# A change to a kernel

A Trainium2 kernel in Tile. Each change is traced through the code before it is run; then its result is given, and at the end why.

## The inputs

From the reference program:

~~~python
D_MODEL = 1024
BATCH = 1
SEQ = 256
DEPTH = 2
N_MIXERS = 2
N_CONV_LAYERS = (DEPTH + 1) // 2
N_ATTN_LAYERS = DEPTH // 2
N_HEADS = 16
HEAD_DIM = D_MODEL // N_HEADS
MOBA_BLOCK = 256
MOBA_TOP_K = 3
Q_CHUNK = 64
CONV_WIDTH = 31
D_FF = 4 * D_MODEL
N_MOD = 6
EPS = 1e-6
kernel_name = "hybrid_conv_moba_adaln_trunk"
_drawn_inputs = setup_inputs
def setup_inputs(seed: int = 0) -> dict:
    key = jax.random.key(seed)
    ks = iter(jax.random.split(key, 32))
    nrm = lambda shape, s: jax.random.normal(next(ks), shape, jnp.float32) * s
    D = D_MODEL
    return {
        "x": nrm((BATCH, SEQ, D), 1.0),
        "c": nrm((BATCH, D), 1.0),
        "ada_w": nrm((DEPTH, D, N_MOD * D), 0.5 * D ** -0.5),
        "ada_b": nrm((DEPTH, N_MOD * D), 0.02),
        "mix_norm_g": 1.0 + nrm((DEPTH, D), 0.1),
        "mlp_norm_g": 1.0 + nrm((DEPTH, D), 0.1),
        "conv_w_in": nrm((N_CONV_LAYERS, D, 2 * D), D ** -0.5),
        "conv_b_in": nrm((N_CONV_LAYERS, 2 * D), 0.02),
        "conv_dw": nrm((N_CONV_LAYERS, CONV_WIDTH, D), CONV_WIDTH ** -0.5),
        "conv_dw_b": nrm((N_CONV_LAYERS, D), 0.02),
        "conv_ln_g": 1.0 + nrm((N_CONV_LAYERS, D), 0.1),
        "conv_ln_b": nrm((N_CONV_LAYERS, D), 0.02),
        "conv_w_out": nrm((N_CONV_LAYERS, D, D), D ** -0.5),
        "conv_b_out": nrm((N_CONV_LAYERS, D), 0.02),
        "attn_w_qkv": nrm((N_ATTN_LAYERS, D, 3 * D), D ** -0.5),
        "attn_q_norm_g": 1.0 + nrm((N_ATTN_LAYERS, HEAD_DIM), 0.1),
        "attn_k_norm_g": 1.0 + nrm((N_ATTN_LAYERS, HEAD_DIM), 0.1),
        "attn_w_o": nrm((N_ATTN_LAYERS, D, D), D ** -0.5),
        "mlp_w1": nrm((DEPTH, D, D_FF), D ** -0.5),
        "mlp_w2": nrm((DEPTH, D_FF, D), D_FF ** -0.5),
    }
def setup_inputs(seed=0):
    import zlib
    import numpy as np
    out = dict(_drawn_inputs(seed))
    spreads = {}
    factors = {'conv_b_in': 8.0,
     'conv_dw_b': 7.632,
     'conv_ln_b': 8.0,
     'conv_b_out': 8.0,
     'attn_q_norm_g': 8.0,
     'attn_k_norm_g': 6.435}
    for name, (base, spread) in spreads.items():
        noise = np.random.default_rng([zlib.crc32(name.encode()), seed]).standard_normal(out[name].shape)
        drawn = base * np.exp(spread * noise) if base else spread * noise
        out[name] = __import__('jax').numpy.asarray(drawn.astype(out[name].dtype))
    for name, factor in factors.items():
        out[name] = (out[name] * factor).astype(out[name].dtype)
    return out
~~~

## The kernel

This version passes the check below. Lines that stand in the diff are not repeated here, as marked.

~~~python
from contextlib import ExitStack
import concourse.bass as bass
import concourse.tile as tile
from concourse import mybir
from concourse.masks import make_identity
from concourse._compat import with_exitstack
F32 = mybir.dt.float32
F32R = mybir.dt.float32r
I32 = mybir.dt.int32
AF = mybir.ActivationFunctionType
OP = mybir.AluOpType
AX = mybir.AxisListType
P = 128
S = 256
D = 1024
KT = D // P
FF = 4096
H = 16
DH = 64
TAPS = 31
# ... lines 21 to 27 stand in the diff
    nc = tc.nc
    sy, act, dve, pool, pe = nc.sync, nc.scalar, nc.vector, nc.gpsimd, nc.tensor
    const = ctx.enter_context(tc.tile_pool(name="const", bufs=1))
    wp = ctx.enter_context(tc.tile_pool(name="wp", bufs=3))
# ... lines 32 to 90 stand in the diff
    dve.memset(onesD, 1.0 / D)
    hsel = const.tile([P, 2], F32, name="hsel")
    dve.memset(hsel, 0.0)
    for h in range(2):
        dve.memset(hsel[h * DH:(h + 1) * DH, h:h + 1], 1.0 / DH)
    sel = const.tile([P, 32], F32, name="sel")
# ... lines 97 to 109 stand in the diff
    gm = const.tile([P, 2, 2, KT], F32, name="gm")
    def rsqrt(v, n):
        y = small.tile([P, 16], F32, name="rsq_y", tag="rsq_y")[:, :n]
        t = small.tile([P, 16], F32, name="rsq_t", tag="rsq_t")[:, :n]
        i = small.tile([P, 16], I32, name="rsq_i", tag="rsq_i")[:, :n]
        dve.tensor_scalar(i, v.bitcast(I32), 1, None, op0=OP.logical_shift_right)
        dve.tensor_scalar(y.bitcast(I32), i, -1.0, float(0x5F3759DF), op0=OP.mult, op1=OP.add)
        for _ in range(3):
            dve.tensor_mul(t, y, y)
# ... lines 119 to 246 stand in the diff
        wh, wl = split(r)
        for j in range(2):
            i = 2 * kp + j
            h = cp.tile([P, S], F32, name="h", bufs=3)
            dve.tensor_scalar(h, xnT[:, i, :], gm[:, 0, 0, i:i + 1], mod[:, 0, 0, i:i + 1], op0=OP.mult, op1=OP.add)
            act.copy(xh[:, i, :S], h)
# ... lines 253 to 267 stand in the diff
            for a in range(2):
                o = 256 * k + P * a
# ... lines 270 to 283 stand in the diff
    for n, i in enumerate(order):
        dve.tensor_sub(vT[:, i, :], vT[:, i, :], mps[:, :S])
        sq = cp.tile([P, S], F32, name="sq", bufs=3)
        act.activation(sq, vT[:, i, :], AF.Square)
        for t in range(2):
            pe.matmul(vps[:, t:t + 1], sq[:, t * P:(t + 1) * P], onesD[:, 0:1], start=(n == 0 and t == 0),
                      stop=(n == KT - 1), skip_group_check=True)
    vv = small.tile([P, 2], F32, name="vv")
    dve.tensor_scalar(vv, vps[:, :2], EPS, None, op0=OP.add)
    rl = rsqrt(vv, 2)
# ... lines 294 to 302 stand in the diff
    for i in range(KT):
        dve.tensor_mul(vT[:, i, :], vT[:, i, :], rps[:, :S])
        act.activation(vT[:, i, :], vT[:, i, :], AF.Silu, bias=V("ln_b", i), scale=V("ln_g", i))
        dve.tensor_copy(yh[:, i, :], vT[:, i, :])
        dve.tensor_sub(yl[:, i, :], vT[:, i, :], yh[:, i, :].bitcast(F32))
    def norm_prep(l, m, i, acc):
        if i == 0:
            act.activation(acc, xT[:, i, :], AF.Square)
        else:
            q = work.tile([P, S], F32, name="nsq")
            act.activation(q, xT[:, i, :], AF.Square)
            dve.tensor_add(acc, acc, q)
        g = gm[:, l, m, i:i + 1]
        act.activation(xh[:, i, :S], xT[:, i, :], AF.Copy, scale=g)
        dve.scalar_tensor_tensor(xl[:, i, :S], xT[:, i, :], g, xh[:, i, :S].bitcast(F32), op0=OP.mult, op1=OP.subtract)
    def norm_shift(l, v):
        sh = mod[:, l, v, :]
        act.copy(xh[:, :, S], sh)
        dve.tensor_sub(xl[:, :, S], sh, xh[:, :, S].bitcast(F32))
    def norm_scale(acc):
        ps = aux("nss")
        for t in range(2):
            pe.matmul(ps[:, t:t + 1], acc[:, t * P:(t + 1) * P], onesD[:, 0:1], start=True, stop=True)
        v = small.tile([P, 2], F32, name="nv")
        dve.tensor_scalar(v, ps[:, :2], EPS, None, op0=OP.add)
        r = rsqrt(v, 2)
        ps = aux("nrs")
# ... lines 330 to 366 stand in the diff
                    for k in range(KT):
# ... lines 368 to 397 stand in the diff
                                             op0=OP.mult, op1=OP.add)
                    if l == 0:
                        norm_prep(1, 0, n, acc)
                if l == 1:
                    po = aux("ot")
                    for j in range(2):
                        for t in range(2):
                            pe.transpose(po[:, t * 256 + j * P:t * 256 + (j + 1) * P],
                                         xT[:, 2 * b + j, t * P:(t + 1) * P], ident)
                    o = mp.tile([P, 512], F32, name="ot", bufs=2)
                    act.copy(o, po)
                    sy.dma_start(out[0, :, b * 256:(b + 1) * 256].rearrange("(t p) n -> p t n", p=P),
# ... lines 410 to 422 stand in the diff
        pool.iota(dist[:, 128:384], pattern=[[1, 256]], base=-128, channel_multiplier=-1,
                  allow_small_or_imprecise_dtypes=True)
# ... lines 425 to 492 stand in the diff
                        o = 256 * k + P * j
                        mm3(ps[:, :NE], wh[:, o:o + P], wl[:, o:o + P], xh[:, k, :], xl[:, k, :],
                            start=(k == 0), stop=(k == KT - 1))
# ... lines 496 to 505 stand in the diff
_OUTS = [((1, 256, 1024), "float32")]
def kernel(**inputs):
    import numpy as np
    import concourse.bacc as bacc
    from concourse.bass_utils import run_bass_kernel_spmd
    nc = bacc.Bacc("TRN2", target_bir_lowering=False, num_devices=1)
    arrays, args = {}, []
    for name in _INS:
        a = np.ascontiguousarray(inputs[name])
        arrays[f"in_{name}_dram"] = a
        args.append(nc.dram_tensor(f"in_{name}_dram", a.shape, mybir.dt.from_np(a.dtype), kind="ExternalInput").ap())
    for i, (shape, dtype) in enumerate(_OUTS):
        args.append(nc.dram_tensor(f"out_{i}_dram", shape, mybir.dt.from_np(np.dtype(dtype)), kind="ExternalOutput").ap())
    with tile.TileContext(nc) as tc:
        trunk(tc, *args)
    r = run_bass_kernel_spmd(nc, [arrays], core_ids=[0])
    return r.results[0]["out_0_dram"]
~~~

## The check

Each version is built for the chip and then run in the instruction-level simulator with its race detector on. The run must end, and the outputs must be finite and agree with the reference within bounds. A version can fail by a data race, a semaphore race, a deadlock, NaN or inf, wrong values, a read of memory that it has not written, or a refusal by the build. The simulator fills memory that was never written with NaN and refuses most reads of bytes that still belong to an earlier tile. Tile gives a tile its slot at its first write; tiles of one tag take their slots in the order in which the code first writes them, while other ready work may be reordered; a deadlock over slots is found when the kernel is built. The race detector takes semaphore waits and drains, with what follows from them, as order. Queue order serves between TensorE's matmuls and transposes, except in the row-tile case below; on another engine it does not order a compute instruction's write after an earlier compute instruction's read, whatever the distance. It also counts as data races, when nothing orders them, two engines on one PSUM bank and 32-partition quadrant, reads included; two matmuls from different row tiles of one tiling mode into one bank and quadrant; and two Pool instructions in which different Q7 cores both read or both write the same 16 partitions, the cores being counted from each operand's start partition. A wait on an engine's compute instruction covers its earlier compute instructions. Most reads of SBUF or PSUM bytes last written under another tensor's name are refused, padding included.

## Change 1, to the kernel above

~~~diff
--- before.py
+++ after.py
@@ -21,7 +21,7 @@
 EPS = 1e-6
 NE = S + 2
 POOL_KT = 3
-PE_CONV = (2, 3, 4, 5, 6, 7)
+PE_CONV = (3, 4, 5, 6, 7)
 @with_exitstack
 def trunk(ctx, tc, x, c, ada_w, ada_b, mix_g, mlp_g, w_in, b_in, dw, dw_b, ln_g, ln_b, w_out, b_out,
           w_qkv, qn_g, kn_g, w_o, w1, w2, out):
@@ -32,59 +32,56 @@
     work = ctx.enter_context(tc.tile_pool(name="work", bufs=3))
     small = ctx.enter_context(tc.tile_pool(name="small", bufs=4))
     mmp = ctx.enter_context(tc.tile_pool(name="mmp", bufs=4, space=bass.MemoryType.PSUM))
-    axp = ctx.enter_context(tc.tile_pool(name="axp", bufs=4, space=bass.MemoryType.PSUM))
+    axp = ctx.enter_context(tc.tile_pool(name="axp", bufs=3, space=bass.MemoryType.PSUM))
     dram = ctx.enter_context(tc.tile_pool(name="dram", bufs=2, space=bass.MemoryType.DRAM))
     def aux(name):
         return axp.tile([P, 512], F32, name=name, tag="ax")
+    def aux1(name):
+        return axp.tile([P, 512], F32, name=name, tag="a1", bufs=1)
     def mm_bank(name):
         return mmp.tile([P, 512], F32, name=name, tag="mm")
     cctx = ExitStack()
     cp = cctx.enter_context(tc.tile_pool(name="conv", bufs=1))
     sctx = ExitStack()
     sp = sctx.enter_context(tc.tile_pool(name="start", bufs=1))
-    xt = sp.tile([P, 2, D], F32, name="xt")
-    sy.dma_start(xt, x[0].rearrange("(t p) d -> p t d", p=P))
-    rows = const.tile([P, P], F32, name="rows")
-    VEC = {}
-    at = 0
-    def put(name, ap, n):
-        nonlocal at
-        act.dma_start(rows[at:at + n, :], ap)
-        VEC[name] = at
-        at += n
-    put("c", c[0].rearrange("(n p) -> n p", p=P), 8)
-    put("mix", mix_g.rearrange("l (n p) -> (l n) p", p=P), 16)
-    put("mlp", mlp_g.rearrange("l (n p) -> (l n) p", p=P), 16)
-    put("b_in", b_in[0].rearrange("(n p) -> n p", p=P), 16)
-    put("dw_b", dw_b[0].rearrange("(n p) -> n p", p=P), 8)
-    put("ln_g", ln_g[0].rearrange("(n p) -> n p", p=P), 8)
-    put("ln_b", ln_b[0].rearrange("(n p) -> n p", p=P), 8)
-    put("b_out", b_out[0].rearrange("(n p) -> n p", p=P), 8)
-    for nm, ap in (("qn", qn_g), ("kn", kn_g)):
-        VEC[nm] = at
-        for h in range(2):
-            act.dma_start(rows[at:at + 1, h * DH:(h + 1) * DH], ap)
-        at += 1
-    nrow = at
-    brow = const.tile([96, P], F32, name="brow")
-    act.dma_start(brow, ada_b.rearrange("l (n p) -> (l n) p", p=P))
     ident = const.tile([P, P], F32, name="ident")
     make_identity(nc, ident)
-    vec = const.tile([P, nrow], F32, name="vec")
-    pv = aux("pv")
-    pe.transpose(pv[:, :nrow], rows[:nrow, :], ident[:nrow, :nrow])
-    dve.tensor_copy(vec, pv[:, :nrow])
+    VEC, cols = {}, {}
+    def v128(ap):
+        return ap.rearrange("l (n p) -> (l n) p", p=P)
+    def stage(name, parts):
+        rows = sp.tile([P, P], F32, name=name + "r")
+        at = 0
+        for nm, ap, n in parts:
+            if ap.shape[-1] == P:
+                act.dma_start(rows[at:at + n, :], ap)
+            else:
+                for h in range(2):
+                    act.dma_start(rows[at:at + 1, h * DH:(h + 1) * DH], ap)
+            VEC[nm] = (name, at)
+            at += n
+        return rows[:at]
+    def stage_t(name, rows):
+        n = rows.shape[0]
+        ps = aux1("vt")
+        pe.transpose(ps[:, :n], rows, ident[:n, :n])
+        cols[name] = const.tile([P, n], F32, name=name)
+        dve.tensor_copy(cols[name], ps[:, :n])
     def V(name, i=0, n=1):
-        return vec[:, VEC[name] + i:VEC[name] + i + n]
+        t, at = VEC[name]
+        return cols[t][:, at + i:at + i + n]
+    rows_a = stage("va", [("c", v128(c), 8)])
+    warm = small.tile([P, 1], F32, name="warm")
+    dve.memset(warm, 0.0)
+    act.activation(warm, warm, AF.Sigmoid)
+    rows_b = stage("vb", [("mix", v128(mix_g), 16), ("adab", v128(ada_b), 96)])
     cond = const.tile([P, KT, 32], F32, name="cond")
     dve.memset(cond, 0.0)
+    stage_t("va", rows_a)
     csig = small.tile([P, KT], F32, name="csig")
     act.activation(csig, V("c", 0, KT), AF.Sigmoid)
     dve.tensor_mul(cond[:, :, 0], V("c", 0, KT), csig)
-    adab = const.tile([P, 96], F32, name="adab")
-    pb = aux("pb")
-    pe.transpose(pb[:, :96], brow, ident[:96, :96])
-    dve.tensor_copy(adab, pb[:, :96])
+    stage_t("vb", rows_b)
     ones1 = const.tile([P, 1], F32, name="ones1")
     dve.memset(ones1, 1.0)
     onesD = const.tile([P, P], F32, name="onesD")
@@ -97,13 +94,11 @@
     dve.tensor_add(sel, ident[:, 0:32], ident[:, 32:64])
     dve.tensor_add(sel, sel, ident[:, 64:96])
     dve.tensor_add(sel, sel, ident[:, 96:128])
-    gqk = const.tile([P, 1], F32, name="gqk")
-    dve.scalar_tensor_tensor(gqk, V("qn"), DH ** -0.5, V("kn"), op0=OP.mult, op1=OP.mult)
     xT = const.tile([P, KT, S], F32, name="xT")
     xh = const.tile([P, KT, NE], F32R, name="xh")
     xl = const.tile([P, KT, NE], F32R, name="xl")
-    pool.memset(xh.bitcast(F32), 0.0)
-    pool.memset(xl.bitcast(F32), 0.0)
+    pool.memset(xh[:, :, S:].bitcast(F32), 0.0)
+    pool.memset(xl[:, :, S:].bitcast(F32), 0.0)
     rs_ext = const.tile([P, NE], F32, name="rs_ext")
     dve.memset(rs_ext, 1.0)
     mod = const.tile([P, 2, 6, KT], F32, name="mod")
@@ -119,128 +114,145 @@
             dve.scalar_tensor_tensor(t, t, -0.5, v, op0=OP.mult, op1=OP.mult)
             dve.scalar_tensor_tensor(y, t, 1.5, y, op0=OP.add, op1=OP.mult)
         return y
+    def raw():
+        return wp.tile([P, 2048], F32, name="raw", bufs=5)
     def load(src):
-        r = wp.tile([P, 2048], F32, name="raw", bufs=5)
+        r = raw()
         sy.dma_start(r, src)
         return r
-    def split(r):
+    def split(r, pool_kt=POOL_KT):
         wh = wp.tile([P, 2048], F32R, name="wh")
         wl = wp.tile([P, 2048], F32R, name="wl")
         act.copy(wh, r)
-        m = 256 * (8 - POOL_KT)
+        m = 256 * (8 - pool_kt)
         dve.tensor_sub(wl[:, :m], r[:, :m], wh[:, :m].bitcast(F32))
         pool.tensor_tensor(wl[:, m:], r[:, m:], wh[:, m:].bitcast(F32), op=OP.subtract)
         return wh, wl
     def wview(w, a):
         return w.rearrange("p (a b) -> p a b", a=a)
+    def kmajor(src):
+        return src.rearrange("(k p) n -> p k n", p=P)
     def mm3(ps, wh, wl, ah, al, start, stop, **kw):
         pe.matmul(ps, wh, ah, start=start, stop=False, **kw)
         pe.matmul(ps, wh, al, start=False, stop=False, **kw)
         pe.matmul(ps, wl, ah, start=False, stop=stop, **kw)
-    def ada_cols(ps, l, col):
-        r = load(ada_w[l, :, col:col + 256].rearrange("(k p) n -> p k n", p=P))
-        rv = wview(r, KT)
-        for k in range(KT):
-            g = k % 4
-            pe.matmul(ps[32 * g:32 * g + 32, :], cond[:, k, :], rv[:, k, :], start=(k < 4), stop=(k >= 4),
-                      tile_position=(0, 32 * g), skip_group_check=True)
-    def ada_part(l, vs, i0):
-        ps = aux("ada")
-        for n, v in enumerate(vs):
-            ada_cols(ps[:, 256 * n:256 * n + 256], l, v * D + (i0 + (2 * n if len(set(vs)) == 1 else 0)) * P)
-        rs = work.tile([P, 512], F32, name="ada_s", bufs=2)
-        act.copy(rs, ps)
-        return rs
     def ada_finish(l, v, i0, rs):
         n = rs.shape[1] // P
-        ps = aux("adac")
+        ps = aux1("adac")
         for i in range(n):
             pe.matmul(ps[:, i:i + 1], rs[:, i * P:(i + 1) * P], ones1, start=True, stop=True)
         m = mod[:, l, v, i0:i0 + n]
-        dve.tensor_add(m, ps[:, :n], adab[:, 48 * l + 8 * v + i0:48 * l + 8 * v + i0 + n])
+        dve.tensor_add(m, ps[:, :n], V("adab", 48 * l + 8 * v + i0, n))
         if v in (1, 4):
             g = V("mix" if v == 1 else "mlp", 8 * l + i0, n)
             dve.scalar_tensor_tensor(gm[:, l, v // 4, i0:i0 + n], m, 1.0, g, op0=OP.add, op1=OP.mult)
-    def ada_half(l, v, half):
-        rs = ada_part(l, (v, v), 4 * half)
-        ada_finish(l, v, 4 * half, rs)
-    ssq = small.tile([P, 2], F32, name="ssq0")
-    junk = sp.tile([P, D], F32, name="junk")
-    for t in range(2):
-        act.activation(junk, xt[:, t], AF.Square, accum_out=ssq[:, t:t + 1])
-    v0 = small.tile([P, 2], F32, name="v0")
-    dve.tensor_scalar(v0, ssq, 1.0 / D, EPS, op0=OP.mult, op1=OP.add)
-    r0 = rsqrt(v0, 2)
-    xn = sp.tile([P, 2, D], F32, name="xn")
-    for t in range(2):
-        dve.tensor_scalar(xn[:, t], xt[:, t], r0[:, t:t + 1], None, op0=OP.mult)
+    def ada_pe(l, parts):
+        ps = aux("ada")
+        for n, (v, q) in enumerate(parts):
+            r = wview(load(kmajor(ada_w[l, :, v * D + q * 256:v * D + (q + 1) * 256])), KT)
+            for k in range(KT):
+                g = k % 4
+                pe.matmul(ps[32 * g:32 * g + 32, 256 * n:256 * n + 256], cond[:, k, :], r[:, k, :], start=(k < 4),
+                          stop=(k >= 4), tile_position=(0, 32 * g), skip_group_check=True)
+        rs = work.tile([P, 512], F32, name="ada_s", bufs=2)
+        act.copy(rs, ps)
+        for n, (v, q) in enumerate(parts):
+            ada_finish(l, v, 2 * q, rs[:, 256 * n:256 * n + 256])
+    dve_acc = {}
+    def ada_dve(l, v, q):
+        r = wview(load(kmajor(ada_w[l, :, v * D + q * 256:v * D + (q + 1) * 256])), KT)
+        if q % 2 == 0:
+            dve_acc[l, v] = work.tile([P, 512], F32, name="ada_a", bufs=2)
+        a = dve_acc[l, v][:, 256 * (q % 2):256 * (q % 2) + 256]
+        dve.tensor_scalar(a, r[:, 0, :], cond[:, 0, 0:1], None, op0=OP.mult)
+        for k in range(1, KT):
+            dve.scalar_tensor_tensor(a, r[:, k, :], cond[:, k, 0:1], a, op0=OP.mult, op1=OP.add)
+        if q % 2 == 1:
+            ada_finish(l, v, 2 * (q - 1), dve_acc[l, v])
     xnT = cp.tile([P, KT, S], F32, name="xnT")
-    for i in range(0, KT, 2):
-        for src, dst, cpy in ((xn, xnT, act.copy), (xt, xT, dve.tensor_copy)):
+    dq = cp.tile([P, KT, 32], F32, name="dq")
+    dwT = cp.tile([P, KT, TAPS], F32, name="dwT")
+    vT = cp.tile([P, KT, S], F32, name="vT")
+    def start_x():
+        xt = sp.tile([P, 2, D], F32, name="xt")
+        sy.dma_start(xt, x[0].rearrange("(t p) d -> p t d", p=P))
+        ssq = small.tile([P, 2], F32, name="ssq0")
+        junk = sp.tile([P, D], F32, name="junk")
+        for t in range(2):
+            act.activation(junk, xt[:, t], AF.Square, accum_out=ssq[:, t:t + 1])
+        v0 = small.tile([P, 2], F32, name="v0")
+        dve.tensor_scalar(v0, ssq, 1.0 / D, EPS, op0=OP.mult, op1=OP.add)
+        r0 = rsqrt(v0, 2)
+        for i in range(0, KT, 2):
             ps = aux("xtp")
             for j in range(2):
                 for t in range(2):
-                    pe.transpose(ps[:, j * S + t * P:j * S + (t + 1) * P],
-                                 src[:, t, (i + j) * P:(i + j + 1) * P], ident)
-            cpy(dst[:, i:i + 2, :].rearrange("p a b -> p (a b)"), ps)
-    Dr = sp.tile([32, KT, P], F32, name="Dr")
-    pool.memset(Dr, 0.0)
-    for g in range(4):
-        for j in range(4):
-            n = 8 if j < 3 else 7
-            pool.dma_start(Dr[8 * g:8 * g + n, :, 32 * j:32 * j + 32],
-                           dw[0, j:j + 4 * (n - 1) + 1:4, :].rearrange("q (i c) -> q i c", c=P)[:, :, 32 * g:32 * g + 32])
-    dwn = 8 - len(PE_CONV)
-    dwr = sp.tile([TAPS, D], F32, name="dwr")
-    pool.dma_start(dwr, dw[0])
-    dq = cp.tile([P, KT, 32], F32, name="dq")
-    ps = aux("dqp")
-    for i in range(KT):
-        pe.matmul(ps[:, 32 * i:32 * i + 32], Dr[:, i, :], ident[:32, :32], start=True, stop=True)
-    dve.tensor_copy(dq.rearrange("p a b -> p (a b)"), ps[:, :256])
-    dwT = cp.tile([P, KT, TAPS], F32, name="dwT")
-    ps = aux("dwp")
-    for i in range(KT):
-        pe.transpose(ps[:, TAPS * i:TAPS * (i + 1)], dwr[:, i * P:(i + 1) * P], ident[:TAPS, :TAPS])
-    dve.tensor_copy(dwT.rearrange("p a b -> p (a b)"), ps[:, :KT * TAPS])
-    vT = cp.tile([P, KT, S], F32, name="vT")
-    mean_ps = [None]
-    nconv = [0]
+                    pe.transpose(ps[:, j * S + t * P:j * S + (t + 1) * P], xt[:, t, (i + j) * P:(i + j + 1) * P], ident)
+            act.copy(xT[:, i:i + 2, :].rearrange("p a b -> p (a b)"), ps)
+        ps = aux("r0b")
+        for t in range(2):
+            pe.transpose(ps[:, t * P:(t + 1) * P], r0[:, t:t + 1].to_broadcast([P, P]), ident)
+        for i in range(KT):
+            dve.tensor_mul(xnT[:, i, :], xT[:, i, :], ps[:, :S])
+    def conv_consts():
+        Dr = sp.tile([32, KT, P], F32, name="Dr")
+        pool.memset(Dr, 0.0)
+        for g in range(4):
+            for j in range(4):
+                n = 8 if j < 3 else 7
+                src = dw[0, j:j + 4 * (n - 1) + 1:4, :].rearrange("q (i c) -> q i c", c=P)
+                pool.dma_start(Dr[8 * g:8 * g + n, :, 32 * j:32 * j + 32], src[:, :, 32 * g:32 * g + 32])
+        dwr = sp.tile([TAPS, D], F32, name="dwr")
+        pool.dma_start(dwr, dw[0])
+        ps = aux1("dqp")
+        for i in range(KT):
+            pe.matmul(ps[:, 32 * i:32 * i + 32], Dr[:, i, :], ident[:32, :32], start=True, stop=True)
+        dve.tensor_copy(dq.rearrange("p a b -> p (a b)"), ps[:, :256])
+        ps = aux1("dwp")
+        for i in range(KT):
+            pe.transpose(ps[:, TAPS * i:TAPS * (i + 1)], dwr[:, i * P:(i + 1) * P], ident[:TAPS, :TAPS])
+        dve.tensor_copy(dwT.rearrange("p a b -> p (a b)"), ps[:, :KT * TAPS])
+    UT = {}
     def conv_tile(i, psa, psg):
         sg = cp.tile([P, S], F32, name="sg", bufs=3)
         act.activation(sg, psg, AF.Sigmoid, bias=V("b_in", 8 + i))
-        u = cp.tile([P, 288], F32, name="u", bufs=3)
+        if i in PE_CONV:
+            u = cp.tile([P, 288], F32, name="u", bufs=3)
+        else:
+            u = cp.tile([P, 288], F32, name=f"u{i}")
         pool.memset(u[:, 0:TAPS - 1], 0.0)
         dve.scalar_tensor_tensor(u[:, TAPS - 1:TAPS - 1 + S], psa, V("b_in", i), sg, op0=OP.add, op1=OP.mult)
-        v = vT[:, i, :]
-        if i in PE_CONV:
-            du = dram.tile([P, 288], F32, name="du")
-            sy.dma_start(du[:, :286], u[:, :286])
-            G = cp.tile([P, 4, 284], F32, name="G", bufs=2)
-            for j in range(4):
-                w = 284 if j < 3 else 283
-                sy.dma_start(G[32 * j:32 * j + 32, :, :w], du.rearrange("(g c) x -> c g x", g=4)[:, :, j:j + w])
-            W = cp.tile([P, 4, 8, 32], F32, name="W", bufs=2)
-            pool.tensor_tensor(W, dq[:, i].rearrange("p (g q) -> p g q", g=4)[:, :, :, None].to_broadcast([P, 4, 8, 32]),
-                               sel[:, None, None, :].to_broadcast([P, 4, 8, 32]), op=OP.mult)
-            pool.memset(G[96:128, :, 283:284], 0.0)
-            ps = aux("cv")
-            for q in range(8):
-                for g in range(4):
-                    pe.matmul(ps[32 * g:32 * g + 32, :S], W[:, g, q, :], G[:, g, 4 * q:4 * q + S],
-                              start=(q == 0), stop=(q == 7), tile_position=(0, 32 * g))
-            act.activation(v, ps[:, :S], AF.Identity, bias=V("dw_b", i))
-        else:
-            dve.tensor_scalar(v, u[:, 0:S], dwT[:, i, 0:1], V("dw_b", i), op0=OP.mult, op1=OP.add)
-            for t in range(1, TAPS):
-                dve.scalar_tensor_tensor(v, u[:, t:t + S], dwT[:, i, t:t + 1], v, op0=OP.mult, op1=OP.add)
-    sctx.close()
+        if i not in PE_CONV:
+            UT[i] = u
+            return
+        du = dram.tile([P, 288], F32, name="du")
+        sy.dma_start(du[:, :286], u[:, :286])
+        G = cp.tile([P, 4, 284], F32, name="G", bufs=2)
+        pool.memset(G[96:128, :, 283:284], 0.0)
+        for j in range(4):
+            w = 284 if j < 3 else 283
+            sy.dma_start(G[32 * j:32 * j + 32, :, :w], du.rearrange("(g c) x -> c g x", g=4)[:, :, j:j + w])
+        W = cp.tile([P, 4, 8, 32], F32, name="W", bufs=2)
+        pool.tensor_tensor(W, dq[:, i].rearrange("p (g q) -> p g q", g=4)[:, :, :, None].to_broadcast([P, 4, 8, 32]),
+                           sel[:, None, None, :].to_broadcast([P, 4, 8, 32]), op=OP.mult)
+        ps = aux("cv")
+        for q in range(8):
+            for g in range(4):
+                pe.matmul(ps[32 * g:32 * g + 32, :S], W[:, g, q, :], G[:, g, 4 * q:4 * q + S],
+                          start=(q == 0), stop=(q == 7), tile_position=(0, 32 * g))
+        act.activation(vT[:, i, :], ps[:, :S], AF.Identity, bias=V("dw_b", i))
+    def conv_dve(i):
+        u, v = UT[i], vT[:, i, :]
+        dve.tensor_scalar(v, u[:, 0:S], dwT[:, i, 0:1], V("dw_b", i), op0=OP.mult, op1=OP.add)
+        for t in range(1, TAPS):
+            dve.scalar_tensor_tensor(v, u[:, t:t + S], dwT[:, i, t:t + 1], v, op0=OP.mult, op1=OP.add)
     banks = [mm_bank("ci") for _ in range(4)]
+    half = [b[:, j * S:(j + 1) * S] for b in banks for j in range(2)]
     for kp in range(4):
-        rs = ada_part(0, (1, 0), 2 * kp)
-        ada_finish(0, 1, 2 * kp, rs[:, 0:256])
-        ada_finish(0, 0, 2 * kp, rs[:, 256:512])
-        r = wp.tile([P, 2048], F32, name="raw", bufs=5)
+        ada_pe(0, ((1, kp), (0, kp)))
+        if kp == 0:
+            start_x()
+        r = raw()
         for j in range(2):
             sy.dma_start(r[:, 1024 * j:1024 * j + 1024].rearrange("p (a n) -> p a n", a=2),
                          w_in[0, (2 * kp + j) * P:(2 * kp + j + 1) * P, :].rearrange("p (a n) -> p a n", a=2)[:, :, :512])
@@ -253,15 +265,23 @@
             dve.tensor_sub(xl[:, i, :S], h, xh[:, i, :S].bitcast(F32))
             for n in range(8):
                 o = 1024 * j + n * P
-                mm3(banks[n // 2][:, (n % 2) * S:(n % 2 + 1) * S], wh[:, o:o + P], wl[:, o:o + P],
-                    xh[:, i, :S], xl[:, i, :S], start=(i == 0 and n % 2 == 0), stop=(i == KT - 1), skip_group_check=True)
+                mm3(half[n], wh[:, o:o + P], wl[:, o:o + P], xh[:, i, :S], xl[:, i, :S],
+                    start=(i == 0 and n % 2 == 0), stop=(i == KT - 1), skip_group_check=True)
+    conv_consts()
+    rows_c = stage("vc", [("b_in", v128(b_in), 16), ("dw_b", v128(dw_b), 8), ("ln_g", v128(ln_g), 8),
+                          ("ln_b", v128(ln_b), 8), ("b_out", v128(b_out), 8), ("mlp", v128(mlp_g), 16),
+                          ("qn", qn_g, 1), ("kn", kn_g, 1)])
+    stage_t("vc", rows_c)
+    sctx.close()
+    gqk = const.tile([P, 1], F32, name="gqk")
+    dve.scalar_tensor_tensor(gqk, V("qn"), DH ** -0.5, V("kn"), op0=OP.mult, op1=OP.mult)
     for i in range(4):
-        conv_tile(i, banks[i // 2][:, (i % 2) * S:(i % 2 + 1) * S], banks[2 + i // 2][:, (i % 2) * S:(i % 2 + 1) * S])
+        conv_tile(i, half[i], half[4 + i])
     for i in range(4, 8):
-        r = wp.tile([P, 2048], F32, name="raw", bufs=5)
+        r = raw()
         for a in range(2):
             sy.dma_start(r.rearrange("p (k a n) -> p k a n", k=KT, a=2)[:, :, a, :],
-                         w_in[0, :, a * D + i * P:a * D + (i + 1) * P].rearrange("(k p) n -> p k n", p=P))
+                         kmajor(w_in[0, :, a * D + i * P:a * D + (i + 1) * P]))
         wh, wl = split(r)
         ps = mm_bank("ci")
         for k in range(KT):
@@ -270,14 +290,17 @@
                 mm3(ps[:, a * S:(a + 1) * S], wh[:, o:o + P], wl[:, o:o + P], xh[:, k, :S], xl[:, k, :S],
                     start=(k == 0 and a == 0), stop=(k == KT - 1), skip_group_check=True)
         conv_tile(i, ps[:, 0:S], ps[:, S:2 * S])
-        if i >= 6:
-            ada_half(0, 2, i - 6)
+    for n in range(2):
+        ada_pe(0, ((2, 2 * n), (2, 2 * n + 1)))
     gb = const.tile([P, KT], F32, name="gb")
     dve.tensor_mul(gb, mod[:, 0, 2, :], V("b_out", 0, 8))
     for i in range(KT):
         dve.tensor_scalar(xT[:, i, :], xT[:, i, :], gb[:, i:i + 1], None, op0=OP.add)
+    for i in range(KT):
+        if i not in PE_CONV:
+            conv_dve(i)
+    order = list(PE_CONV) + [i for i in range(KT) if i not in PE_CONV]
     mps = aux("mean")
-    order = [i for i in range(KT)]
     for n, i in enumerate(order):
         pe.matmul(mps[:, :S], onesD, vT[:, i, :], start=(n == 0), stop=(n == KT - 1))
     vps = aux("var")
@@ -294,9 +317,6 @@
     rps = aux("rps")
     for t in range(2):
         pe.transpose(rps[:, t * P:(t + 1) * P], rl[:, t:t + 1].to_broadcast([P, P]), ident)
-    for v in (4, 3, 5):
-        for hf in range(2):
-            ada_half(0, v, hf)
     lp = cctx.enter_context(tc.tile_pool(name="lnout", bufs=1))
     yh = lp.tile([P, KT, S], F32R, name="yh")
     yl = lp.tile([P, KT, S], F32R, name="yl")
@@ -330,37 +350,40 @@
         for t in range(2):
             pe.transpose(ps[:, t * P:(t + 1) * P], r[:, t:t + 1].to_broadcast([P, P]), ident)
         dve.tensor_copy(rs_ext[:, :S], ps[:, :S])
-    def kouter(src, ah, al, gate, l, m):
+    def kouter(src, ah, al, gate, l, m, between=None):
         banks = [mm_bank("ko") for _ in range(4)]
+        o8 = [b[:, j * S:(j + 1) * S] for b in banks for j in range(2)]
         for kp in range(4):
-            r = load(src[2 * kp * P:(2 * kp + 2) * P, :].rearrange("(k p) n -> p k n", p=P))
-            wh, wl = split(r)
+            wh, wl = split(load(kmajor(src[2 * kp * P:(2 * kp + 2) * P, :])))
             for j in range(2):
                 i = 2 * kp + j
                 for n in range(8):
                     o = 1024 * j + n * P
-                    mm3(banks[n // 2][:, (n % 2) * S:(n % 2 + 1) * S], wh[:, o:o + P], wl[:, o:o + P],
-                        ah[:, i, :], al[:, i, :], start=(i == 0 and n % 2 == 0), stop=(i == KT - 1), skip_group_check=True)
+                    mm3(o8[n], wh[:, o:o + P], wl[:, o:o + P], ah[:, i, :], al[:, i, :],
+                        start=(i == 0 and n % 2 == 0), stop=(i == KT - 1), skip_group_check=True)
+        if between:
+            between()
         acc = work.tile([P, S], F32, name="acc", bufs=2)
         norm_shift(l, 3)
         for n in range(KT):
-            dve.scalar_tensor_tensor(xT[:, n, :], banks[n // 2][:, (n % 2) * S:(n % 2 + 1) * S],
-                                     gate[:, n:n + 1], xT[:, n, :], op0=OP.mult, op1=OP.add)
+            dve.scalar_tensor_tensor(xT[:, n, :], o8[n], gate[:, n:n + 1], xT[:, n, :], op0=OP.mult, op1=OP.add)
             norm_prep(l, m, n, acc)
         norm_scale(acc)
-    kouter(w_out[0], yh, yl, mod[:, 0, 2, :], 0, 1)
+    def ada_late():
+        for v in (4, 3):
+            for n in range(2):
+                ada_pe(0, ((v, 2 * n), (v, 2 * n + 1)))
+    kouter(w_out[0], yh, yl, mod[:, 0, 2, :], 0, 1, ada_late)
     cctx.close()
-    def scaled(ps, pl):
-        t = pl.tile([P, NE], F32, name="tx", bufs=4)
-        dve.tensor_mul(t, ps[:, :NE], rs_ext)
-        return t
-    def mlp(l, ada):
+    def mlp(l, slots):
+        def fill():
+            for f in slots.pop(0) if slots else ():
+                f()
         with tc.tile_pool(name=f"mlp{l}", bufs=1) as mp:
             sh = mp.tile([P, FF // P, S], F32R, name="sh")
             sl = mp.tile([P, FF // P, S], F32R, name="sl")
             for b in range(FF // 256):
-                r = load(w1[l, :, b * 256:(b + 1) * 256].rearrange("(k p) n -> p k n", p=P))
-                wh, wl = split(r)
+                wh, wl = split(load(kmajor(w1[l, :, b * 256:(b + 1) * 256])))
                 for j in range(2):
                     f = 2 * b + j
                     ps = mm_bank("m1")
@@ -368,30 +391,28 @@
                         o = 256 * k + P * j
                         mm3(ps[:, :NE], wh[:, o:o + P], wl[:, o:o + P], xh[:, k, :], xl[:, k, :],
                             start=(k == 0), stop=(k == KT - 1))
-                    t = scaled(ps, mp)
+                    t = mp.tile([P, NE], F32, name="tx", bufs=4)
+                    dve.tensor_mul(t, ps[:, :NE], rs_ext)
                     s = mp.tile([P, S], F32, name="s2", bufs=4)
                     act.activation(s, t[:, :S], AF.Relu, bias=t[:, S:S + 1])
                     act.activation(s, s, AF.Square)
                     dve.tensor_copy(sh[:, f, :], s)
                     dve.tensor_sub(sl[:, f, :], s, sh[:, f, :].bitcast(F32))
-                if ada:
-                    ada.pop(0)()
+                fill()
             acc = work.tile([P, S], F32, name="acc", bufs=2)
             if l == 0:
                 norm_shift(1, 0)
             for b in range(D // 256):
                 ps = mm_bank("m2")
                 for kc in range(4):
-                    r = load(w2[l, kc * D:(kc + 1) * D, b * 256:(b + 1) * 256].rearrange("(k p) n -> p k n", p=P))
-                    wh, wl = split(r)
+                    wh, wl = split(load(kmajor(w2[l, kc * D:(kc + 1) * D, b * 256:(b + 1) * 256])))
                     for j in range(2):
                         for k in range(KT):
                             o = 256 * k + P * j
                             kk = kc * KT + k
                             mm3(ps[:, j * S:(j + 1) * S], wh[:, o:o + P], wl[:, o:o + P], sh[:, kk, :], sl[:, kk, :],
                                 start=(kk == 0 and j == 0), stop=(kk == FF // P - 1), skip_group_check=True)
-                    if ada and kc < 3:
-                        ada.pop(0)()
+                    fill()
                 for j in range(2):
                     n = 2 * b + j
                     dve.scalar_tensor_tensor(xT[:, n, :], ps[:, j * S:(j + 1) * S], mod[:, l, 5, n:n + 1], xT[:, n, :],
@@ -410,13 +431,12 @@
                                  o.rearrange("p (t n) -> p t n", t=2))
             if l == 0:
                 norm_scale(acc)
-            while ada:
-                ada.pop(0)()
-    later = []
-    for v in (1, 0, 2, 4, 3, 5):
-        for hf in range(2):
-            later.append(lambda v=v, hf=hf: ada_half(1, v, hf))
-    mlp(0, later)
+    seq = [(0, 5), (1, 1), (1, 0), (1, 2), (1, 4)]
+    seq = [lambda l=l, v=v, q=q: ada_dve(l, v, q) for l, v in seq for q in range(4)]
+    slots = [[] for _ in range(32)]
+    for n, f in enumerate(seq):
+        slots[n * 30 // len(seq)].append(f)
+    mlp(0, slots)
     with tc.tile_pool(name="attn", bufs=1) as ap:
         dist = ap.tile([P, 384], F32, name="dist")
         pool.iota(dist[:, 0:128], pattern=[[1, 128]], base=0, channel_multiplier=-1, allow_small_or_imprecise_dtypes=True)
@@ -425,68 +445,87 @@
         for a, w, base in ((0, 128, 0), (128, 256, 128)):
             pool.affine_select(dist[:, a:a + w], dist[:, a:a + w], pattern=[[-1, w]], base=base, channel_multiplier=1,
                                compare_op=OP.is_ge, fill=-1e30)
+        slopes = ap.tile([P, H], F32, name="slopes")
+        for h in range(H):
+            pool.memset(slopes[:, h:h + 1], 2.0 ** (-8.0 * (h + 1) / H))
         oh = ap.tile([P, KT, S], F32R, name="oh")
         ol = ap.tile([P, KT, S], F32R, name="ol")
-        def pair(i, t, tq, tk, tv):
-            q = ap.tile([P, S], F32, name="q", bufs=2)
-            k = ap.tile([P, S], F32, name="k", bufs=2)
-            v = ap.tile([P, S], F32, name="v", bufs=2)
+        qt = (slice(0, 128), slice(128, 384))
+        def heads4(b, tx):
+            q = [ap.tile([P, S], F32, name="q", bufs=4) for _ in range(2)]
+            k = [ap.tile([P, S], F32, name="k", bufs=4) for _ in range(2)]
+            v = [ap.tile([P, S], F32, name="v", bufs=4) for _ in range(2)]
             st = aux("st")
-            for m, (src, dst) in enumerate(((tq, q), (tk, k))):
-                dve.tensor_scalar(dst, src[:, :S], src[:, S:S + 1], None, op0=OP.add)
-                sq = ap.tile([P, S], F32, name="asq", bufs=3)
-                act.activation(sq, dst, AF.Square)
+            for z, dst in ((0, q), (1, k)):
+                for j in range(2):
+                    t = tx[z, j]
+                    sq = ap.tile([P, S], F32, name="asq", bufs=4)
+                    act.activation(sq, t[:, :S], AF.Square, bias=t[:, S:S + 1])
+                    for tt in range(2):
+                        o = 8 * z + 4 * j + 2 * tt
+                        pe.matmul(st[:, o:o + 2], sq[:, tt * P:(tt + 1) * P], hsel, start=True, stop=True)
+                    dve.tensor_scalar(dst[j], t[:, :S], t[:, S:S + 1], None, op0=OP.add)
+            vs = small.tile([P, 16], F32, name="vs")
+            dve.tensor_scalar(vs, st[:, :16], EPS, None, op0=OP.add)
+            r = rsqrt(vs, 16)
+            rb = ap.tile([P, 8, DH], F32, name="rb", bufs=2)
+            dve.tensor_copy(rb, r[:, 8:16, None].to_broadcast([P, 8, DH]))
+            kb = aux("kb")
+            for n in range(4):
+                pe.transpose(kb[:, n * P:(n + 1) * P], rb[:, 2 * n:2 * n + 2, :].rearrange("p a b -> p (a b)"), ident)
+            for j in range(2):
+                dve.scalar_tensor_tensor(k[j], k[j], gqk, kb[:, j * S:(j + 1) * S], op0=OP.mult, op1=OP.mult)
+            pvt = aux("pvt")
+            for j in range(2):
+                t = tx[2, j]
+                dve.tensor_scalar(v[j], t[:, :S], t[:, S:S + 1], None, op0=OP.add)
                 for tt in range(2):
-                    pe.matmul(st[:, 4 * m + 2 * tt:4 * m + 2 * tt + 2], sq[:, tt * P:(tt + 1) * P], hsel, start=True, stop=True)
-            vs = small.tile([P, 8], F32, name="vs")
-            dve.tensor_scalar(vs, st[:, :8], EPS, None, op0=OP.add)
-            r = rsqrt(vs, 8)
-            rb = ap.tile([P, 4, DH], F32, name="rb", bufs=2)
-            dve.tensor_copy(rb, r[:, 4:8, None].to_broadcast([P, 4, DH]))
-            kb = aux("kb")
-            for tt in range(2):
-                pe.transpose(kb[:, tt * P:(tt + 1) * P], rb[:, 2 * tt:2 * tt + 2, :].rearrange("p a b -> p (a b)"), ident)
-            dve.scalar_tensor_tensor(k, k, gqk, kb[:, :S], op0=OP.mult, op1=OP.mult)
-            dve.tensor_scalar(v, tv[:, :S], tv[:, S:S + 1], None, op0=OP.add)
-            pvt = aux("pvt")
-            for tt in range(2):
-                pe.transpose(pvt[:, tt * P:(tt + 1) * P], v[:, tt * P:(tt + 1) * P], ident)
-            vt = ap.tile([P, 2, P], F32, name="vt", bufs=2)
-            act.copy(vt.rearrange("p a b -> p (a b)"), pvt[:, :S])
-            po = aux("po")
-            for h in range(2):
-                hs = slice(h * DH, (h + 1) * DH)
-                slope = 2.0 ** (-8.0 * (2 * i + h + 1) / H)
-                bias = ap.tile([P, 384], F32, name="bias", bufs=2)
-                act.activation(bias, dist, AF.Copy, scale=slope)
-                ss = aux("ss")
-                pe.matmul(ss[:, 0:128], q[hs, 0:128], k[hs, 0:128], start=True, stop=False, skip_group_check=True)
-                pe.matmul(ss[:, 128:384], q[hs, 128:256], k[hs, 0:256], start=False, stop=True, skip_group_check=True)
-                p = ap.tile([P, 384], F32, name="p", bufs=2)
-                mx = small.tile([P, 2], F32, name="mx")
-                sm = small.tile([P, 2], F32, name="sm")
-                for tt, a, b in ((0, 0, 128), (1, 128, 384)):
-                    dve.scalar_tensor_tensor(p[:, a:b], ss[:, a:b], r[:, 2 * tt + h:2 * tt + h + 1], bias[:, a:b],
-                                             op0=OP.mult, op1=OP.add)
-                    dve.tensor_reduce(mx[:, tt:tt + 1], p[:, a:b], axis=AX.X, op=OP.max, negate=True)
-                    act.activation(p[:, a:b], p[:, a:b], AF.Exp, bias=mx[:, tt:tt + 1], accum_out=sm[:, tt:tt + 1])
-                dve.reciprocal(sm, sm)
-                for tt, a, b in ((0, 0, 128), (1, 128, 384)):
-                    dve.tensor_scalar(p[:, a:b], p[:, a:b], sm[:, tt:tt + 1], None, op0=OP.mult)
-                pt = aux("pt")
-                for n in range(3):
-                    pe.transpose(pt[:, n * P:(n + 1) * P], p[:, n * P:(n + 1) * P], ident)
-                pT = ap.tile([P, 384], F32, name="pT", bufs=2)
-                act.copy(pT, pt[:, :384])
-                pe.matmul(po[hs, 0:256], vt[:, 0, hs], pT[:, 0:256], start=True, stop=False, skip_group_check=True)
-                pe.matmul(po[hs, 128:256], vt[:, 1, hs], pT[:, 256:384], start=False, stop=True, skip_group_check=True)
-            act.copy(oh[:, i, :], po[:, :S])
-            dve.tensor_sub(ol[:, i, :], po[:, :S], oh[:, i, :].bitcast(F32))
+                    pe.transpose(pvt[:, (2 * j + tt) * P:(2 * j + tt + 1) * P], v[j][:, tt * P:(tt + 1) * P], ident)
+            vt = ap.tile([P, 4, P], F32, name="vt", bufs=2)
+            act.copy(vt.rearrange("p a b -> p (a b)"), pvt)
+            po = None
+            for j in range(2):
+                for h in range(2):
+                    hs = slice(h * DH, (h + 1) * DH)
+                    hd = 4 * b + 2 * j + h
+                    bias = ap.tile([P, 384], F32, name="bias", bufs=3)
+                    pool.tensor_tensor(bias, dist, slopes[:, hd:hd + 1].to_broadcast([P, 384]), op=OP.mult)
+                    ss = aux("ss")
+                    pe.matmul(ss[:, 0:128], q[j][hs, 0:128], k[j][hs, 0:128], start=True, stop=False,
+                              skip_group_check=True)
+                    pe.matmul(ss[:, 128:384], q[j][hs, 128:256], k[j][hs, 0:256], start=False, stop=True,
+                              skip_group_check=True)
+                    p = ap.tile([P, 384], F32, name="p", bufs=4)
+                    mx = small.tile([P, 2], F32, name="mx")
+                    sm = small.tile([P, 2], F32, name="sm")
+                    for tt in range(2):
+                        o = 4 * j + 2 * tt + h
+                        dve.scalar_tensor_tensor(p[:, qt[tt]], ss[:, qt[tt]], r[:, o:o + 1], bias[:, qt[tt]],
+                                                 op0=OP.mult, op1=OP.add)
+                        dve.tensor_reduce(mx[:, tt:tt + 1], p[:, qt[tt]], axis=AX.X, op=OP.max, negate=True)
+                        act.activation(p[:, qt[tt]], p[:, qt[tt]], AF.Exp, bias=mx[:, tt:tt + 1],
+                                       accum_out=sm[:, tt:tt + 1])
+                    dve.reciprocal(sm, sm)
+                    for tt in range(2):
+                        dve.tensor_scalar(p[:, qt[tt]], p[:, qt[tt]], sm[:, tt:tt + 1], None, op0=OP.mult)
+                    pt = aux("pt")
+                    for n in range(3):
+                        pe.transpose(pt[:, n * P:(n + 1) * P], p[:, n * P:(n + 1) * P], ident)
+                    pT = ap.tile([P, 384], F32, name="pT", bufs=3)
+                    act.copy(pT, pt[:, :384])
+                    if po is None:
+                        po = aux1("po")
+                    oc = po[hs, j * S:(j + 1) * S]
+                    pe.matmul(oc, vt[:, 2 * j, hs], pT[:, 0:256], start=(j == 0), stop=False, skip_group_check=True)
+                    pe.matmul(oc[:, 128:256], vt[:, 2 * j + 1, hs], pT[:, 256:384], start=False, stop=True,
+                              skip_group_check=True)
+                i = 2 * b + j
+                act.copy(oh[:, i, :], po[:, j * S:(j + 1) * S])
+                dve.tensor_sub(ol[:, i, :], po[:, j * S:(j + 1) * S], oh[:, i, :].bitcast(F32))
         for b in range(4):
             tx = {}
             for z in range(3):
-                r = load(w_qkv[0, :, z * D + b * 256:z * D + (b + 1) * 256].rearrange("(k p) n -> p k n", p=P))
-                wh, wl = split(r)
+                wh, wl = split(load(kmajor(w_qkv[0, :, z * D + b * 256:z * D + (b + 1) * 256])))
                 for j in range(2):
                     ps = mm_bank("qkv")
                     for k in range(KT):
@@ -496,10 +535,10 @@
                     t = ap.tile([P, NE], F32, name="tqkv", bufs=8)
                     dve.tensor_mul(t, ps[:, :NE], rs_ext)
                     tx[z, j] = t
-            for j in range(2):
-                pair(2 * b + j, None, tx[0, j], tx[1, j], tx[2, j])
+            heads4(b, tx)
+            ada_dve(1, 3, b)
         kouter(w_o[0], oh, ol, mod[:, 1, 2, :], 1, 1)
-    mlp(1, [])
+    mlp(1, [[lambda q=q: ada_dve(1, 5, q)] for q in range(4)])
 _INS = ["x", "c", "ada_w", "ada_b", "mix_norm_g", "mlp_norm_g", "conv_w_in", "conv_b_in", "conv_dw", "conv_dw_b",
         "conv_ln_g", "conv_ln_b", "conv_w_out", "conv_b_out", "attn_w_qkv", "attn_q_norm_g", "attn_k_norm_g",
         "attn_w_o", "mlp_w1", "mlp_w2"]
~~~

### Trace

1. Hunks in order.
 - `PE_CONV` drops tile 2, so tiles 0, 1, 2 take the DVE path.
 - `axp` goes to 3 banks of tag "ax", and `aux1` adds one bank of tag "a1".
 - Constants go through `stage`/`stage_t` into `va`, `vb`, `vc`.
 - The `xh`/`xl` memsets shrink to columns S onward.
 - `ada_pe` and `ada_dve` replace the old ada helpers. `start_x` drops `xn`. `conv_dve` is delayed and its `u{i}` kept. The mean order changes.
 - `kouter` gets `between`. `mlp` takes `slots` and `fill`.
 - Attention becomes `heads4`, with a shared `po`, `slopes` and Pool bias.

2. PSUM banks: mmp 4 + ax 3 + a1 1 = 8, which fits exactly. Does a holder of "a1" ever need a second one? `stage_t`, `adac`, `dqp` and `dwp` are each copied out before the next first write. `po` is first written in head j=0, h=0 and read out by `dve.tensor_sub(ol[:, i, :], po[...` at j=1, and `ada_dve(1, 3, b)` comes only after `heads4`. No cycle.

3. Three "ax" slots. The mean section holds `mps` and `vps`, and `rps` is the third. In `heads4`, `st` is read into `vs` before `kb` is needed, and `kb` and `pvt` are drained by `k[j]` and `vt`. Each head takes `ss` then `pt`, and `pt` waits only on `ss` and its softmax. The order of first writes can always advance.

4. `po` accumulation. For h=0, `hs` covers quadrants 0 and 1; for h=1, quadrants 2 and 3. At j=0 `start=(j == 0)` clears the bank's bits on those quadrants and writes columns 0:256; the second matmul adds on 128:256. At j=1 there is no start. Do columns 256:512 add onto stale data? Their bits were cleared at j=0 and not set since, so they overwrite, which is the rule the Trainium skill's PSUM page states. K is 128 in these matmuls, so they all use one row tile. The two `ss` matmuls of one head share a row tile, and each head takes its own `ss` tile.

5. `ada_pe`. Group n=0 finishes k=0..7 before n=1 starts with `start=(k < 4)`. The new start clears bits only, and the columns are disjoint, so the first sum survives. `ada_finish` sums partitions through `ones1`, which also fits `ada_dve`, whose accumulator holds per-partition products.

6. Constants. `V("adab")` and `V("mix")` come from `vb`, staged before the first `ada_pe`. `b_in`, `dw_b`, `qn`, `kn`, `mlp` come from `vc`, before `gqk`, `conv_tile` and the v=4 use in `ada_late`. `stage` for `vc` writes 16+8+8+8+8+16+1+1 = 66 rows. All covered.

7. Convolution. `u{i}` has its own tag for each of tiles 0..2, and it lives until its last reader, `conv_dve`. `vT[:, i]` for every i is written before the mean matmuls. `G` column 283 on partitions 96:128 comes from the memset; DMA j=3 writes widths 0:283. Disjoint and complete.

8. Space, at 32-byte padding. const 29344, wp 5·8192+6·8192 = 90112, work 4096+4096+3072+2048 = 13312, small about 2048: base 134816. Conv 51808 plus start 22016 gives 208640. Attention adds 66368 and gives 201184. The mlp pool adds 65536+4224+4096+4096 = 77952 and gives 212768, against about 208 KiB. It fits narrowly, though the Trainium skill gives the usable size only as approximately 208 KiB, so a small doubt remains about the build.

9. `slots` schedule: does every `mod` column exist before its reader? `seq` has 5·4 = 20 entries, and `slots[n * 30 // len(seq)]` gives n=0→0, 1→1, 2→3, 3→4, 4→6, 7→10, 8→12, 9→13, 10→15, 11→330//20 = 16, 19→28. `mlp` calls `fill()` once per b in the first loop, FF//256 = 16 trips, consuming slots 0..15. The second loop's 4·4 calls consume 16..31.

10. Readers of these. `mod[:, 0, 5]` is n=0..3, slots 0..4, before the first w2 epilogue: fine. `gm[:, 1, 0]` is from (1,1), slots 6..10, before `norm_prep(1, 0, n, acc)`: fine. (1,2) and (1,4) end at slots 22 and 28, before attention's `kouter`: fine.

11. Pair (1,0) is n=8..11, slots 12, 13, 15, 16. `ada_finish` runs only for odd q: at q=1 (slot 13) it writes `mod[:, 1, 0, 0:4]`, and at q=3 (slot 16) `mod[:, 1, 0, 4:8]`. Between the loops stands `if l == 0: norm_shift(1, 0)`, after slot 15 and before slot 16. It does `sh = mod[:, l, v, :]` and `act.copy(xh[:, :, S], sh)`, reading all eight columns.

12. Could anything else have written `mod[:, 1, 0, 4:8]` by then? `mod = const.tile([P, 2, 6, KT]...)` is followed directly by `gm`, with no memset. Earlier `ada_pe` calls use l=0 only, and earlier `ada_dve` calls write (0,5), (1,1) and the first half of (1,0). Could Tile move the later write ahead? No: it keeps the traced order of accesses, so the `tensor_add` into those columns is a write after this read. The 16 bytes per partition are therefore never written when read.

13. Remaining places. `mlp(1, ...)` has 4 slots for (1,5), all consumed in the first loop. (1,3) finishes at b=3, before `norm_shift(l, 3)`. `ada_late` runs before `norm_shift(0, 3)`. The `bias` product on Pool has SBUF operands only. `bufs=2` for `ada_a` suffices, since each is finished before the next but one begins.

14. Weighing. The read in step 11 happens on every schedule: columns 4:8 of layer 1's shift are consumed one slot too early. The tight mlp space could only matter if the usable size were a little under 208 KiB. The forecast is a read of never-written memory.

Verdict before the run: it reads memory that it has not written, or goes out of bounds (chance of passing: 4 in 100).

### Result

The version read memory that it had not written, or went out of bounds.

~~~text
RuntimeError: Attempt to read data for sbuf tensor mod_126 (id: 22) accessed memory that's partially uninitialized
~~~

## Trying a fix

Step 11 found it: `mod_126` in the message is `mod`, partially uninitialized because `norm_shift(1, 0)` precedes slot 16. A repair must place all of (1, 0) in slots 0 to 15; exchanging it with (1, 1) does so, since `norm_prep(1, 0, n, acc)` comes only after slot 19.

~~~diff
--- before.py
+++ after.py
@@ -432,5 +432,5 @@
             if l == 0:
                 norm_scale(acc)
-    seq = [(0, 5), (1, 1), (1, 0), (1, 2), (1, 4)]
+    seq = [(0, 5), (1, 0), (1, 1), (1, 2), (1, 4)]
     seq = [lambda l=l, v=v, q=q: ada_dve(l, v, q) for l, v in seq for q in range(4)]
     slots = [[] for _ in range(32)]
~~~

Pair (1, 0) now takes slots 6, 7, 9 and 10, so all eight shift columns exist at `norm_shift(1, 0)`. Pair (1, 1) ends at slot 16, three slots before the first w2 epilogue reads `gm[:, 1, 0]`. Tile counts and space stay the same. What remains is a fault in the attention part that the early stop hid, such as the shared `po` bank or a race; the traced order there looks sound. Chance of passing: 87 in 100.

The patched version passed the check.

The run confirms that exchanging the two pairs cures the fault in the simulator; the patched version was not run on a chip. The exchange adds no wait that the data does not need, and keeps every slot and the early `norm_shift(1, 0)`. That a repair must place all of (1, 0) in slots 0 to 15 was too strict: moving `norm_shift(1, 0)` behind slot 16 would also put the read after the write, since the columns that it writes are next read in the attention part. It gives up only the earlier place of pair (1, 1), whose last entry now sits in slot 16, three slots before its first reader. No other place needs mending.

## Why change 1 failed

The deciding rule is the check's: most reads of SBUF or PSUM must follow a write of the same bytes under the same tensor's name, and Tile keeps the traced order of the two rather than moving a producer forward.

In the kernel before the change, the 12 `later` entries were popped one per trip of the first loop, so the two halves of (1, 0) ended by b = 3.

On a chip, `act.copy(xh[:, :, S], sh)` would take whatever SBUF held there into the qkv shift, by the code: harmful.

The trace in hindsight. Steps 9 to 12 decided it, above all step 11's slot 16 against the call after slot 15. Step 8's doubt about the build is settled: the failing version reached the simulator, and the patched version, with the same pools, passed. That pass also supports steps 2 to 7 and 13, in the simulator only. No step rested on left-out lines; step 8 alone leaned on an approximate limit.

To carry over. When work that produces a table is spread over numbered slots, compute the slot of the last producer and compare it with the call that reads the whole table, counting which slots each loop consumes before that call.
